# A change to a kernel

A Trainium2 kernel in raw Bass. Each change is traced through the code before it is run; then its result is given, and at the end why.

## The inputs

From the reference program:

~~~python
D_MODEL = 1024
BATCH = 1
SEQ = 256
DEPTH = 2
PLE_DIM = 256
N_MIXERS = 2
D_FF = 2816
FFN_HALF = 0.5
MLA_HEADS = 16
MLA_Q_RANK = 512
MLA_KV_RANK = 256
MLA_NOPE = 64
MLA_ROPE = 32
MLA_V = 64
ROPE_THETA = 10000.0
FOX_HEADS = 16
FOX_HEAD_DIM = 64
Q_BLOCK = 128
EPS = 1e-6
N_MLA_LAYERS = (DEPTH + N_MIXERS - 1) // N_MIXERS
N_FOX_LAYERS = DEPTH // N_MIXERS
DEPTH_2 = 1
CHUNK = 64
CONV_A_GROUPS = 8
CONV_A_GROUP_DIM = D_MODEL // 16
CONV_A_DIM = CONV_A_GROUPS * CONV_A_GROUP_DIM
CONV_A_WIDTH = 3
DN_HEADS = 4
DN_HEAD_DIM = D_MODEL // 8
DN_DIM = DN_HEADS * DN_HEAD_DIM
DN_CONV_WIDTH = 4
MIX_DIM = CONV_A_DIM + DN_DIM
IN_PROJ_DIM = 3 * CONV_A_DIM + 4 * DN_DIM + 2 * DN_HEADS
N_GROUPS = 4
EXPERTS_PER_GROUP = 8
N_EXPERTS = N_GROUPS * EXPERTS_PER_GROUP
TOP_K = 2
EXPERT_FF = D_MODEL // 2
MOE_BLOCK = 128
_drawn_inputs = setup_inputs
def setup_inputs(seed=0):
    out = dict(first_inputs(seed))
    for name, value in second_inputs(seed + 1).items():
        if name != "x":
            out[name + "_2"] = value
    return out
def setup_inputs(seed=0):
    import zlib
    import numpy as np
    out = dict(_drawn_inputs(seed))
    spreads = {}
    factors = {'dn_norm_g_2': 3.085, 'conv_a_norm_g_2': 2.703, 'ffn_norm_g_2': 2.696}
    for name, (base, spread) in spreads.items():
        noise = np.random.default_rng([zlib.crc32(name.encode()), seed]).standard_normal(out[name].shape)
        drawn = base * np.exp(spread * noise) if base else spread * noise
        out[name] = __import__('jax').numpy.asarray(drawn.astype(out[name].dtype))
    for name, factor in factors.items():
        out[name] = (out[name] * factor).astype(out[name].dtype)
    return out
~~~

## The kernel

This version passes the check below. Parts that the changes do not touch are left out, as marked.

~~~python
from contextlib import ExitStack
import numpy as np
import concourse.bass as bass
from concourse import mybir
P = 128
T = 256
D = 1024
KD = D // P
DEPTH = 2
FF = 2816
FFC = FF // P
PLE = 256
EPS = 1e-6
H = 16
QR, KVR, NOPE, ROPE, DV = 512, 256, 64, 32, 64
# ... lines 16 to 18 left out
NE, NG, EPG, EFF = 32, 4, 8, 512
EC = EFF // P
CAP = 32
QUAD = P // CAP
CT = 24
RING = 4
HIGH = 2
MCT = 16
# ... lines 27 to 36 left out
AXX = mybir.AxisListType.X
def chunks_of(tiles):
    return -(-tiles // CT)
def stream_plan():
    sizes = []
    for layer in range(DEPTH):
        sizes.append((f"ffn1_{layer}", FFC + 1))
        if layer == 0:
            sizes += [("mla_in", 3), ("mla_k", 1), ("mla_q", 2), ("mla_v", 1), ("mla_o", chunks_of(64))]
        else:
            sizes += [("fox_qkv", chunks_of(192)), ("fox_o", chunks_of(64))]
        sizes += [(f"ffn2_{layer}", FFC + 1), (f"ple_{layer}", chunks_of(80))]
# ... lines 49 to 54 left out
PLAN, N_CHUNKS = stream_plan()
def last_chunk_of(slot):
    return max(n for n in range(N_CHUNKS) if n % RING == slot)
RING_KB, MOE_KB = CT * P * 4 // 1024, MCT * P * 4 // 1024
def dense_chunks_before(place):
    lo, hi = place * MOE_KB, (place + 1) * MOE_KB
    under = [j for j in range(RING) if j * RING_KB < hi and (j + 1) * RING_KB > lo]
    return max(last_chunk_of(j) for j in under) + 1
_under_ring = sorted(range(6), key=dense_chunks_before)
_early = [place for place in _under_ring if dense_chunks_before(place) <= PLAN["mix_out"]]
# ... lines 65 to 76 left out
for _name, _n in [("mla_in", 4), ("mla_k", 4), ("mla_q", 8), ("mla_v", 4), ("mla_o", 4), ("ple_0", 8),
# ... lines 78 to 86 left out
for _name, _n in [("ffn1_0", FFC + 1), ("ffn2_0", FFC + 1), ("ffn1_1", FFC + 1), ("fox_qkv", chunks_of(192)),
                  ("ffn2_1", FFC + 1)]:
# ... lines 89 to 92 left out
FFNS = ["ffn1_0", "ffn2_0", "ffn1_1", "ffn2_1"]
def held_tiles(n):
    for name in FFNS:
        if n == PLAN[name]:
            return 0, 2 * KD
        if n == PLAN[name] + FFC:
            return 2 * KD, 3 * KD
    return 0, CT
GU = {"ffn1_0": 0, "ffn2_0": FFC, "ffn1_1": 2 * FFC, "ffn2_1": 3 * FFC, "moe": 4 * FFC}
# ... lines 102 to 124 left out
def two_block_kernel(nc, xT, pT, pos, par, weights, experts, out):
    with ExitStack() as ctx:
# ... lines 127 to 135 left out
        ring_lo = rounded_view("ring_lo", [P, RING, CT * P])
        ring = sb("ring", [P, RING, CT * P])
# ... lines 138 to 143 left out
        act_hi = sb("act_hi", [P, 2, T], F32R)
# ... lines 145 to 150 left out
        rstd = sb("rstd", [P, 2, T])
# ... lines 152 to 163 left out
        expg = sb("expg", [P, 2, T])
        gate_r = sb("gate_r", [P, 2, T])
        act_lo = rounded_view("act_lo", [P, 2, T])
# ... lines 167 to 171 left out
        sqh = sb("sqh", [P, 2, 2, T])
# ... lines 173 to 194 left out
        route = sqh[:, :, :, :].rearrange("p a b t -> p (a b t)")[:, 0:2 * 352].rearrange("p (c n) -> p c n", c=2)
# ... lines 196 to 227 left out
        GATE, UP = (B[0], B[2]), (B[1], B[3])
        def high_of(n):
            return high_first if any(n == PLAN[name] for name in FIRST) else high[:, n % HIGH, :]
# ... lines 231 to 243 left out
        slot_in = [sem(f"slot_in{j}") for j in range(RING)]
        ring_free = sem("ring_free")
# ... lines 246 to 253 left out
        high_in, low_in, x_high, x_low, act_parts = (
            sem("high_in"), sem("low_in"), sem("x_high"), sem("x_low"), sem("act_parts"))
# ... lines 256 to 259 left out
        gu_ready, sig_ready, glu_step, act_ready, acc_ready = (
            sem("gu_ready"), sem("sig_ready"), sem("glu_step"), sem("act_ready"), sem("acc_ready"))
# ... lines 262 to 320 left out
        def _(sp):
# ... lines 322 to 324 left out
            for j in range(RING):
                sp.dma_start(ring[:, j, :], weights[j]).then_inc(slot_in[j], 16)
            sp.dma_start(pin[:], pT).then_inc(p_in, 16)
            whole = N_CHUNKS // RING
            with sp.Fori(1, whole) as r:
                for j in range(RING):
                    sp.wait_ge(ring_free, r * RING + (j - RING + 1))
                    sp.dma_start(ring[:, j, :], weights[r * RING + j]).then_inc(slot_in[j], 16)
            for n in range(whole * RING, N_CHUNKS):
                sp.wait_ge(ring_free, n - RING + 1)
                sp.dma_start(ring[:, n % RING, :], weights[n]).then_inc(slot_in[n % RING], 16)
            for n, place in enumerate(MOE_ORDER):
                if place < 6:
                    sp.wait_ge(ring_free, dense_chunks_before(place))
                elif place < 9:
                    sp.wait_ge(ring_free, PLAN["mix_out"])
                elif place < MOE_FIRST - 1:
# ... lines 342 to 350 left out
            with sp.Fori(0, rounds) as r:
# ... lines 352 to 362 left out
        def _(pool):
# ... lines 364 to 371 left out
            st.link(nc.gpsimd.affine_select(out=ident[:], in_=ident[:], compare_op=ALU.not_equal, fill=1.0, base=0,
                                            pattern=[[-1, P]], channel_multiplier=1))
            for i in range(1 - QUAD, QUAD):
                st.link(nc.gpsimd.affine_select(out=stack[:], in_=stack[:], compare_op=ALU.not_equal, fill=1.0,
                                                base=CAP * i, pattern=[[-1, P]], channel_multiplier=1))
            st.link(nc.gpsimd.affine_select(out=upper[:], in_=upper[:], compare_op=ALU.is_ge, fill=0.0, base=0,
                                            pattern=[[1, P]], channel_multiplier=-1))
            st.link(nc.gpsimd.affine_select(out=mask, in_=mask, compare_op=ALU.is_ge, fill=NEG, base=0,
                                            pattern=[[-1, P]], channel_multiplier=1))
            for i in range(7):
# ... lines 382 to 385 left out
                st.link(nc.gpsimd.affine_select(out=up, in_=up, compare_op=ALU.is_ge, fill=0.0, base=0,
                                                pattern=[[-2 * w, P // (2 * w)], [0, w]], channel_multiplier=1))
                st.link(nc.gpsimd.affine_select(out=up, in_=up, compare_op=ALU.is_ge, fill=0.0, base=w - 1,
# ... lines 389 to 397 left out
        def _(pe):
            owed = [0]
            def mm(o, l, r, start, stop, inc=None):
# ... lines 401 to 403 left out
                elif owed[0]:
                    ins.then_inc(ring_free, owed[0])
                    owed[0] = 0
                return ins
            def chunk_in(n):
                pe.wait_ge(slot_in[n % RING], 16 * (n // RING + 1))
            def tile(n, i, c0=0, c1=P):
                return ring[:, n % RING, i * P + c0:i * P + c1]
# ... lines 412 to 415 left out
            def split_tile(n, i, width=1):
                return high_of(n)[:, i * P:(i + width) * P], ring_lo[:, n % RING, i * P:(i + width) * P]
            def split_in(name, c):
                if c or name not in FIRST:
                    pe.wait_ge(low_in, SPLIT_AT[name] + c)
                else:
                    pe.wait_ge(first_low, FIRST[name] + 1)
            def split_x(k, c0=0, c1=T):
                return x_hi[:, k, c0:c1], x_lo[:, k, c0:c1]
            class Tiles:
                def __init__(self, name, split=False):
                    self.at, self.i, self.name, self.split = PLAN[name], 0, name, split
                def next(self, c0=0, c1=P, width=1, hold=False):
                    n, i = self.at + self.i // CT, self.i % CT
                    if self.split:
                        if i == 0:
                            split_in(self.name, self.i // CT)
# ... lines 433 to 437 left out
                    return ring[:, n % RING, i * P + c0:(i + width - 1) * P + c1]
                def used(self):
                    if self.i % CT == 0:
                        owed[0] += 1
                def end(self):
                    if self.i % CT:
                        owed[0] += 1
# ... lines 445 to 460 left out
            def head_sums(g, bank, lhsT):
                pe.wait_ge(hn_sq, g + 1)
                mm(B[bank][:, :], lhsT, sqh[:, g % 2, :, :].rearrange("p a t -> p (a t)"), True, True, hn_sum)
            def gated(name):
                base, gu0, f = PLAN[name], GU[name], FFNS.index(name)
                def product(bank, slot, part, k, inc=None):
                    w_hi, w_lo = split_tile(slot, part * KD + k)
                    mm(bank[:, :].rearrange("p (a t) -> p a t", a=2), w_hi, x_parts[:, :, k, :], k == 0, False)
                    mm(bank[:, 0:T], w_lo, x_hi[:, k, :], False, k == KD - 1, inc)
                def gate_up(slot, par):
                    for part, bank in enumerate((GATE[par], UP[par])):
                        for k in range(KD):
                            product(bank, slot, part, k, gu_ready if part and k == KD - 1 else None)
                def first_gate_up(slot):
                    for k in range(KD):
                        pe.wait_ge(x_low, X_AT[name] + k + 1)
                        if k == KD - 1:
                            late_norm_sums(name)
                        for part, bank in enumerate((GATE[0], UP[0])):
                            product(bank, slot, part, k, gu_ready if part and k == KD - 1 else None)
                def down(slot, par, start, stop):
                    for m in range(KD):
                        inc = (acc_ready if m % 2 else None) if stop else (ring_free if m == KD - 1 else None)
                        three(OUTB[m // 2][:, (m % 2) * T:(m % 2 + 1) * T], split_tile(slot, 2 * KD + m),
                              (act_hi[:, par, :], act_lo[:, par, :]), start and m % 2 == 0, stop, inc)
                chunks0 = SPLIT_AT[name]
                split_in(name, 0)
                first_gate_up(base)
                owed[0] += 1
                split_in(name, 1)
# ... lines 491 to 503 stand in the diff
                owed[0] += 1
            def attention(first, kq, free, entry, closing):
                for i in range(H + 5):
                    free(i)
                    if i == 2:
                        entry()
                    if i == H + 4:
                        closing()
                    if i < H:
                        a = first + i
                        if i >= 2:
                            pe.wait_ge(expd, a - 1)
                        s = B[a % 2]
                        for cols, q0, k1 in ((0, 0, P), (P, P, T)):
                            ql, kl = kq(i, q0, q0 + P, 0, k1)
                            mm(s[:, cols:cols + k1], ql, kl, True, False)
                            mm(s[:, cols + k1 - P:cols + k1], ident_r[:], mask_r[:], False, True,
                               scores if cols else None)
                    if 2 <= i <= H + 1:
                        a = first + i - 2
                        pe.wait_ge(expd, a + 1)
                        for j in range(3):
# ... lines 526 to 588 left out
            latents = PLAN["mla_in"]
            def latent_cols(k, c0, c1):
                n = latents + k // 3
                return ring[:, n % RING, (k % 3) * D + c0:(k % 3) * D + c1]
# ... lines 593 to 603 left out
                       mix_sum if c and j else None)
            def turn(t, src, rows):
                if t >= 4:
                    pe.wait_ge(tp_free, t - 3)
                for j in range(2):
                    for c in range(2):
                        ins = nc.tensor.transpose(B[t % 4][0:rows, j * T + c * P:j * T + (c + 1) * P], src(j, c), ident[:])
                ins.then_inc(tp_ready, 1)
            for k in range(KD):
                if k == 5:
                    pe.wait_ge(lin_free, LIN["mla_in"] + 2)
                    turn(0, lambda j, c: kv_lat[:, c, j * P:(j + 1) * P], P)
                for c in range(2):
                    mm(OUTB[2 + c][:, :], hn[:, k, c * P:(c + 1) * P], latent_cols(k, 0, QR), k == 0, k == KD - 1,
                       lin_ready if k == KD - 1 else None)
                if k % 3 == 2 or k == KD - 1:
                    owed[0] += 1
            def token_units(lin, chunk, i, lat, nk, width, chunks=(0, 1)):
                for c in chunks:
                    bank = bank_free(LIN[lin] + 2 * i + c)
                    for k in range(nk):
                        mm(bank[:, 0:width], oT[:, lat + k, c * P:(c + 1) * P],
                           ring[:, chunk % RING, (i % 2 * nk + k) * width:(i % 2 * nk + k + 1) * width], k == 0,
# ... lines 627 to 638 stand in the diff
                    turn((3 if which else 11) + p, lambda j, c: tokens[:, which, c, 2 * p + j, :], QK)
            pe.wait_ge(tp_free, 3)
            for i in range(4):
                if i % 2 == 0:
                    chunk_in(PLAN["mla_q"] + i // 2)
                token_units("mla_q", PLAN["mla_q"] + i // 2, i, 0, 4, 384)
                if i % 2:
                    owed[0] += 1
                if i < 2:
                    turn_heads(1, 4 * i)
                    turn_heads(1, 4 * i + 2)
                else:
                    turn_heads(0, 2 * (i - 2))
            chunk_in(PLAN["mla_v"])
            token_units("mla_v", PLAN["mla_v"], 0, 4, 2, 512)
            turn_heads(0, 4)
            turn_heads(0, 6)
            token_units("mla_v", PLAN["mla_v"], 1, 4, 2, 512, (0,))
            def mla_free(i):
                if i < 3:
                    pe.wait_ge(tp_free, 17 + i)
                if i == 3:
                    pe.wait_ge(lin_free, LIN["mla_v"] + 4)
            def mla_entry():
                token_units("mla_v", PLAN["mla_v"], 1, 4, 2, 512, (1,))
                owed[0] += 1
# ... lines 665 to 681 left out
            def two_units(i, ks=range(KD)):
                banks = [bank_free(LIN["fox_qkv"] + 2 * i + c) for c in range(2)]
                for k in ks:
                    n, t = divmod(4 * (i * KD + k), CT)
                    if t == 0:
                        split_in("fox_qkv", n)
                    if i == 0:
                        pe.wait_ge(x_low, X_AT["mix_1"] + k + 1)
                    for c in range(2):
                        x, w = split_x(k, c * P, (c + 1) * P), split_tile(PLAN["fox_qkv"] + n, t, 4)
# ... lines 692 to 699 left out
                    if t == CT - 4:
                        owed[0] += 1
# ... lines 702 to 946 left out
            def expert_mm(o, l, r, start, stop, inc=None):
# ... lines 948 to 950 left out
                elif owed_moe[0]:
# ... lines 952 to 965 left out
            def moe_gathered():
# ... lines 967 to 975 left out
                def gate_up(r, x, at):
                    if x % QUAD == 0:
                        pe.wait_ge(gather_act, r + x // QUAD + 1)
                        pe.wait_ge(gather_dve, r + x // QUAD + 1)
                    s0 = CAP * (x % QUAD)
                    for half in range(2):
                        for i in range(2):
                            arrived(r, at + 2 * half + i)
                        for part in range(2):
                            for k in range(4 * half, 4 * half + 4):
                                g = CAP * (k % QUAD)
                                expert_mm(B[part][g:g + CAP, :], gathered[:, k, s0:s0 + CAP],
                                     four_tiles(at, 8 * k + 4 * part), half == 0, half == 1,
                                     ex_gu if part == 1 and k == KD - 1 else None)
                        owed_moe[0] += 2
# ... lines 991 to 1010 left out
                def quad(r, first=False, last=False):
                    for p in range(2):
                        at = 8 + 12 * p
                        more = not last or p == 0
                        if more:
                            gate_up(r, 2 * p + 2, at)
# ... lines 1017 to 1031 left out
                        if more:
                            gate_up(r, 2 * p + 3, at + 6)
# ... lines 1034 to 1043 left out
                gate_up(0, 0, 0)
                turn_parts(0, 0)
                gate_up(0, 1, 4)
# ... lines 1047 to 1049 left out
                with pe.Fori(1, last) as r:
# ... lines 1051 to 1057 left out
            def moe_dense():
# ... lines 1059 to 1082 left out
                def down(r, p, h, at, start=False):
                    pe.wait_ge(act_ready, r * (QUAD * EC) + (2 * p + 2) * EC)
                    for e in range(2):
                        arrived(r, at + e)
                        for m in (2 * h, 2 * h + 1):
                            for o in range(KD):
                                expert_mm(OUTB[o // 2][:, (o % 2) * T:(o % 2 + 1) * T],
                                          four_tiles(at + e, 8 * (m % 2) + o, 1), dense_act(2 * p + e)[:, m, :],
                                          start and e == 0 and m == 0 and o % 2 == 0, True)
                    owed_moe[0] += 2
                def four_experts(r, first=False, last=False):
                    for p in range(2):
# ... lines 1095 to 1098 left out
                        down(r, p, 0, at + (4 if more else 0), first and p == 0)
                        if more:
                            gate(r, 2 * p + 3, at + 6)
                        down(r, p, 1, at + (10 if more else 2))
# ... lines 1103 to 1106 left out
                with pe.Fori(1, NE // QUAD - 1) as r:
# ... lines 1108 to 1111 left out
            assert owed[0] == 0
# ... lines 1113 to 1119 left out
            assert owed[0] <= 1
        @block.scalar
        def _(act_e):
# ... lines 1123 to 1129 left out
            def root(name, dim):
# ... lines 1131 to 1134 left out
                nc.scalar.activation(rstd[:, n % 2, :], lnv[:, n % 2, 0:T], ACT.Exp, scale=-0.5).then_inc(norm_rstd, 1)
# ... lines 1136 to 1138 left out
            def updates(name):
                product = {"ffn2_0": "mla_o", "ffn2_1": "fox_o", "ffn_2": "mix_out"}.get(name)
                if product:
                    return lin_free, lambda i: LIN[product] + i + 1
# ... lines 1143 to 1145 left out
            def pair_squares(first, ready, src):
                for j in range(2):
# ... lines 1148 to 1151 left out
                    nc.scalar.activation(sqh[:, g % 2, :, :].rearrange("p a t -> p (a t)"), src(j), ACT.Square).then_inc(hn_sq, 1)
# ... lines 1153 to 1162 left out
            def high_part(n, reg=0, wait=True, done=high_in):
                act_e.wait_ge(slot_in[n % RING], reg * 16 + 16 * (n // RING + 1))
                if wait:
                    act_e.wait_ge(ring_free, reg * RING + (n - 1))
                lo, hi = held_tiles(n)
                nc.scalar.activation(high_of(n)[:, lo * P:hi * P], ring[:, n % RING, lo * P:hi * P],
                                     ACT.Copy).then_inc(done, 1)
            def first_high_part(name):
                high_part(PLAN[name], wait=False, done=first_high)
# ... lines 1172 to 1182 left out
                return at, count(i)
            def ffn_inputs(name):
                nc.scalar.preload_act_table_set("natural_log")
                for i in range(KD // 2):
                    x_high_pair(name, i)
                    square_pair(i)
                high_part(PLAN[name] + 2, wait=False)
            def dense_ffn(name, follower=None):
                base = PLAN[name]
                root(name, D)
                nc.scalar.preload_act_table_set("silu_and_others")
                def silu_part(c, b, reg=0):
                    act_e.wait_ge(gate_scaled, reg + (GU[name] + c + 1))
                    nc.scalar.activation(expg[:, b, :], gate_r[:, b, :], ACT.Silu).then_inc(sig_ready, 1)
                silu_part(0, 0)
                for j in range(RING):
                    if j:
                        high_part(base + 2 + j)
                    silu_part(1 + j, (1 + j) % 2)
                with act_e.Fori(1, (FFC - 2) // RING) as r:
                    for j in range(RING):
                        high_part(base + 2 + j, reg=r)
# ... lines 1205 to 1212 stand in the diff
                        a = first + i
                        act_e.wait_ge(row_max, a + 1)
                        if i >= 2:
                            act_e.wait_ge(turned, a - 1)
                        for b, (c0, c1) in enumerate(((0, P), (P, 3 * P))):
                            ins = nc.scalar.activation(probs[:, a % 2, c0:c1], B[a % 2][:, c0:c1], ACT.Exp,
                                                       bias=nmax[:, a, b:b + 1], accum_out=psums[:, b, a:a + 1])
                        ins.then_inc(expd, 1)
                    if i >= 8 and i % 4 == 0:
                        four = (i - 8) // 4
                        act_e.wait_ge(o_turned, first // 4 + four + 1)
                        nc.scalar.activation(oT[:, 2 * four:2 * four + 2, :].rearrange("p a t -> p (a t)"),
                                             B[4 + four][:, :], ACT.Copy).then_inc(o_ready, 1)
            def ple(layer, follower, product):
                name = f"ple_{layer}"
                nc.scalar.preload_act_table_set("natural_log")
                for i in range(KD // 2):
                    act_e.wait_ge(*pair_ready(name, i))
                    for k in (2 * i, 2 * i + 1):
                        nc.scalar.activation(oT[:, k, :], h[:, k, :], ACT.Copy, scale=col("g_" + name, k)).then_inc(norm_out, 1)
                for i in range(KD // 2):
                    square_pair(i)
                root(name, D)
                nc.scalar.preload_act_table_set("sigmoid_and_others")
                for m in range(KD):
                    act_e.wait_ge(ple_t, KD * layer + m + 1)
                    nc.scalar.activation(expg[:, m % 2, :], expg[:, m % 2, :], ACT.Sigmoid).then_inc(ple_e, 1)
                    if m == 5:
                        if product in FIRST:
                            first_high_part(product)
                        else:
                            high_part(PLAN[product], wait=False)
                    if m == 7:
                        high_part(PLAN[product] + 1, wait=False)
# ... lines 1247 to 1252 left out
                if product in FIRST:
                    high_part(PLAN[product] + 2, wait=False)
# ... lines 1255 to 1264 left out
            for c in range(1, 3):
                high_part(PLAN["ffn1_0"] + c, wait=False)
# ... lines 1267 to 1294 left out
                ins.then_inc(tp_free, 1)
            def flat_rows(t, lo, n=2, rows=P):
                return t[0:rows, lo:lo + n, :].rearrange("p a t -> p (a t)")
            def heads_out(which, first):
                for p in (first, first + 1):
                    turned_out((3 if which else 11) + p, flat_rows(kT if which else qT, 2 * p, rows=QK),
                               [col("mla_kn") if which else gq[:, 0:1]])
            def head_squares(i):
                lin, n = ("mla_k", 512) if i < 2 else ("mla_q", 384)
                for c in range(2):
                    unit = LIN[lin] + 2 * (i if i < 2 else i - 2) + c
                    act_e.wait_ge(lin_ready, unit + 1)
                    if i >= 2:
                        act_e.wait_ge(head_ss, i - 1)
                    nc.scalar.activation(squared[:, 2 * (i % 2) + c, 0:n], OUTB[unit % 4][:, 0:n],
                                         ACT.Square).then_inc(head_sq, 1)
            def head_roots(i):
                ss, rs = head_stats(i)
                act_e.wait_ge(head_ss, i + 1)
                ln = lnv[:, i % 2, 16:16 + 2 * ss.shape[2]].rearrange("p (c n) -> p c n", c=2)
                st.link(nc.scalar.activation(ln, ss, ACT.Ln, bias=eps_col[:, 0:1], scale=1.0 / QK))
                nc.scalar.activation(rs, ln, ACT.Exp, scale=-0.5).then_inc(head_rs, 1)
            latent_norm(0, B[0:2], KVR)
# ... lines 1318 to 1327 stand in the diff
                if i < 2:
                    heads_out(1, 4 * i)
                head_roots(2 + i)
                if i < 2:
                    heads_out(1, 4 * i + 2)
                else:
                    heads_out(0, 2 * (i - 2))
            heads_out(0, 4)
            heads_out(0, 6)
            attention(0)
            first_high_part("ffn2_0")
            high_part(PLAN["ffn2_0"] + 1, wait=False)
            ffn_inputs("ffn2_0")
            dense_ffn("ffn2_0")
            ple(0, "ffn1_1", "ffn1_1")
            nc.scalar.activation(f_high[:], col("w_f", 0, KD * H), ACT.Copy).then_inc(f_split, 1)
            dense_ffn("ffn1_1", "fox_qkv")
            fox = PLAN["fox_qkv"]
            nc.scalar.preload_act_table_set("natural_log_exp_and_others")
            for i in range(KD // 2):
                x_high_pair("mix_1", i)
            high_part(fox + 1)
            for i in range(KD // 2):
# ... lines 1351 to 1356 left out
            def fox_squares(i):
                for c in range(2):
# ... lines 1359 to 1361 left out
                    nc.scalar.activation(sqh[:, c, :, :].rearrange("p a t -> p (a t)"), OUTB[unit % 4][:, :], ACT.Square,
# ... lines 1363 to 1410 left out
            high_part(PLAN["ffn2_1"] + 1, wait=False)
# ... lines 1412 to 1414 left out
            mix, L = PLAN["mix_in"], LIN["mix_in"]
# ... lines 1416 to 1418 left out
            nc.scalar.activation(rstd[:, 1, :], lnv[:, 1, 0:T], ACT.Exp, scale=-0.5)
# ... lines 1420 to 1476 left out
            for c in range(2):
# ... lines 1478 to 1480 left out
                nc.scalar.activation(sqh[:, g % 2, :, :].rearrange("p a t -> p (a t)").rearrange("p (n t) -> p n t", t=P),
# ... lines 1482 to 1509 left out
            def moe_gathered():
# ... lines 1511 to 1517 left out
                def gate_silu(r, x):
                    act_e.wait_ge(ex_turned, r * QUAD + x + 1)
                    nc.scalar.activation(expg[:, 0, 0:P].rearrange("p (m s) -> p m s", s=CAP), turned_part(0),
# ... lines 1521 to 1540 left out
                with act_e.Fori(0, NE // QUAD - 1) as r:
# ... lines 1542 to 1548 left out
            with act_e.Else():
                with act_e.Fori(0, NE * EC // 2) as r:
                    for j in range(2):
                        act_e.wait_ge(gu_ready, r * 2 + (GU["moe"] + j + 1))
                        nc.scalar.activation(expg[:, j, :], B[j][:, 0:T], ACT.Silu).then_inc(sig_ready, 1)
            residual_norm("final")
        @block.vector
        def _(dve):
            st = Steps(dve, dve_step)
            V = nc.vector
            def norm_apply(name, src, nk, gain, dst):
                n = NORM[name]
                dve.wait_ge(norm_rstd, n + 1)
                for k in range(nk):
                    ins = V.scalar_tensor_tensor(out=dst[:, k, :], in0=src[:, k, :], scalar=col(gain, k),
                                                 in1=rstd[:, n % 2, :], op0=ALU.mult, op1=ALU.mult)
                    ins.then_inc(norm_out, 1)
            def add_residual(bank, i, scale, inc):
                hh = h[:, 2 * i:2 * i + 2, :].rearrange("p a t -> p (a t)")
                ins = V.scalar_tensor_tensor(out=hh, in0=bank[:, :], scalar=scale, in1=hh, op0=ALU.mult, op1=ALU.add)
# ... lines 1569 to 1571 left out
            def low_tiles(n, lo, hi):
                cols = slice(lo * P, hi * P)
                return V.tensor_tensor(ring_lo[:, n % RING, cols], ring[:, n % RING, cols],
                                       high_of(n)[:, cols].bitcast(F32), ALU.subtract)
            def low_part(name, c, reg=0, between=None):
                n = PLAN[name] + c
                dve.wait_ge(high_in, reg * RING + (SPLIT_AT[name] + c))
# ... lines 1579 to 1584 left out
            def first_low_part(name):
                dve.wait_ge(first_high, FIRST[name] + 1)
                low_tiles(PLAN[name], *held_tiles(PLAN[name])).then_inc(first_low, 1)
            def silu_times_up(b, wait_sig, at, reg, gate_row, to):
                dve.wait_ge(sig_ready, wait_sig)
                V.tensor_tensor(gate_r[:, b, :], B[b][:, T:2 * T], expg[:, b, :], ALU.mult).then_inc(glu_step, 1)
                dve.wait_ge(glu_step, reg + (at + 1))
# ... lines 1592 to 1596 left out
                                           in1=x_hi[:, k, :].bitcast(F32), op0=ALU.mult,
                                           op1=ALU.subtract).then_inc(x_low, 1)
            def add_square(name, i):
                dve.wait_ge(norm_sq, SQ_AT[name] + i + 1)
                ins = V.tensor_tensor(h_sq[0], h_sq[0], h_sq[i], ALU.add)
                if i == KD // 2 - 1:
                    ins.then_inc(norm_part, 1)
                else:
                    st.link(ins)
            def add_squares(name):
                for i in range(1, KD // 2):
                    add_square(name, i)
            def dense_ffn(name, follower=None, product=None, between=None):
                f, gu0 = FFNS.index(name), GU[name]
                n = NORM[name]
                if name == "ffn1_0":
                    low_part(name, 1)
                    low_part(name, 2)
                def halves(bank):
                    return bank[:, :].rearrange("p (a t) -> p t a", a=2)
                def scaled_gate(c, b, reg=0):
                    dve.wait_ge(gu_ready, reg + (gu0 + c + 1))
# ... lines 1619 to 1636 stand in the diff
                act_part(0, 0)
                for j in range(RING):
                    if j:
                        low_part(name, 2 + j, 0, lambda: scaled_gate(1 + j, (1 + j) % 2))
                    else:
                        scaled_gate(1, 1)
                    act_part(1 + j, (1 + j) % 2)
                with dve.Fori(1, (FFC - 2) // RING) as r:
                    for j in range(RING):
                        low_part(name, 2 + j, r, lambda: scaled_gate(1 + j, (1 + j) % 2, r * RING))
                        act_part(1 + j, (1 + j) % 2, r * RING)
                if product:
# ... lines 1649 to 1657 stand in the diff
                    if follower and i:
                        x_low_pair(follower, i - 1)
                if follower:
                    x_low_pair(follower, 3)
            def attention(first, entry):
                for i in range(H + 4):
                    if i == 2:
                        entry()
                    if i < H:
                        a = first + i
                        dve.wait_ge(scores, a + 1)
                        for b, (c0, c1) in enumerate(((0, P), (P, 3 * P))):
                            ins = V.tensor_reduce(nmax[:, a, b:b + 1], B[a % 2][:, c0:c1], AXX, ALU.max, negate=True)
                        ins.then_inc(row_max, 1)
                    if 2 <= i <= H + 1:
                        a = first + i - 2
                        dve.wait_ge(turned, a + 1)
                        V.tensor_copy(pT_sb[:, a % 2, :], B[2 + a % 2][:, 0:3 * P]).then_inc(pt_ready, 1)
                    if i >= 7 and i % 4 == 3:
                        four = (i - 7) // 4
                        a = first + 4 * four
                        dve.wait_ge(pv_done, a + 4)
# ... lines 1680 to 1705 left out
            def ple(layer, follower, product, between=None):
# ... lines 1707 to 1709 left out
                for m in range(KD):
# ... lines 1711 to 1713 left out
                    V.tensor_tensor(expg[:, b, :], bank[:, 0:T], rstd[:, NORM[name] % 2, :], ALU.mult).then_inc(ple_t, 1)
                    dve.wait_ge(ple_e, KD * layer + m + 1)
                    V.tensor_tensor(act[:, b, :], bank[:, T:2 * T], expg[:, b, :], ALU.mult).then_inc(lin_free, 1)
                    dve.wait_ge(lin_free, LIN[name] + m + 1)
                    ins = V.tensor_tensor(h[:, m, :], h[:, m, :], act[:, b, :], ALU.add)
# ... lines 1719 to 1726 left out
                    if m == 5:
                        if product in FIRST:
                            first_low_part(product)
                        else:
                            low_part(product, 0)
                x_low_pair(follower, 3)
                add_square(follower, 3)
                low_part(product, 1)
                if product in FIRST:
                    low_part(product, 2)
            def rotate(x, c, s, a, b, out, inc=None):
# ... lines 1738 to 1742 left out
                ins = V.tensor_tensor(out, a, b, ALU.add)
# ... lines 1744 to 1755 left out
            for part in (PI2_A, PI2_B, PI2_C):
                st.link(V.scalar_tensor_tensor(out=ang, in0=turns, scalar=-part, in1=ang, op0=ALU.mult, op1=ALU.add))
# ... lines 1758 to 1767 left out
            def rope_tables():
# ... lines 1769 to 1771 left out
                st.link(V.tensor_scalar(cos, cos, -2.0, 1.0, ALU.mult, ALU.add))
# ... lines 1773 to 1782 left out
            for i in range(1, KD // 2):
                dve.wait_ge(mix_sq, i + 1)
                ins = V.tensor_tensor(sq[:, 0:2, :], sq[:, 0:2, :], sq[:, 2 * i:2 * i + 2, :], ALU.add)
# ... lines 1786 to 1788 left out
            def mean_square(ss, width):
# ... lines 1790 to 1793 left out
                st.done(V.tensor_scalar(v, ss, 1.0 / width, EPS, ALU.mult, ALU.add))
                return v, t
            def sharpened(r, v, t):
                st.link(V.tensor_tensor(t, r, r, ALU.mult))
                st.link(V.tensor_tensor(t, t, v, ALU.mult))
                st.link(V.tensor_scalar(t, t, -0.5, 1.5, ALU.mult, ALU.add))
# ... lines 1800 to 1815 left out
            for c in range(2):
                st.link(V.tensor_tensor(own[:, c, :], pe_tok[:, 0, c, :], pe_tok[:, 0, c, :], ALU.mult))
                st.link(V.tensor_reduce(pe_ss[:, c:c + 1], own[:, c, :], AXX, ALU.add))
# ... lines 1819 to 1829 left out
            for i in range(6):
                is_k = i < 2
                part, n, w = (i, 8, NOPE) if is_k else (i - 2, 4, QK)
                unit = LIN["mla_k" if is_k else "mla_q"] + 2 * part
                mine = tokens[:, 1 if is_k else 0, :, n * part:n * part + n, :]
                ss, rs = head_stats(i)
                for c in range(2):
                    dve.wait_ge(head_sq, 2 * i + c + 1)
                    ins = V.tensor_reduce(ss[:, c, :], squared[:, 2 * (i % 2) + c, 0:n * w].rearrange("p (h e) -> p h e", e=w),
                                          AXX, ALU.add)
                if is_k:
                    st.link(ins)
                    ins = V.tensor_tensor(ss, ss, pe_ss.rearrange("p (c a) -> p c a", a=1).to_broadcast([P, 2, n]), ALU.add)
# ... lines 1843 to 1881 left out
            def fox_heads(i):
                ss, rs = head_stats(i, 8)
                for c in range(2):
                    dve.wait_ge(head_sq, 12 + 2 * i + c + 1)
                    ins = V.tensor_reduce(ss[:, c, :], sqh[:, c, :, :].rearrange("p a (h e) -> p (a h) e", e=64), AXX, ALU.add)
# ... lines 1887 to 1905 left out
            for c in range(2):
                st.done(V.scalar_tensor_tensor(out=zf[:, c * H:(c + 1) * H], in0=B[3][:, c * H:(c + 1) * H],
                                               scalar=mix_r[:, c:c + 1], in1=col("b_f", 0, H), op0=ALU.mult, op1=ALU.add))
# ... lines 1909 to 1945 left out
            rho, rho2 = rstd[:, 1, :], rstd[:, 0, :]
# ... lines 1947 to 1955 left out
            def conv(g, first, count, done=None, between=None):
# ... lines 1957 to 1960 left out
                for tap in range(1, 4):
# ... lines 1962 to 1964 left out
                    for n in tiles:
                        ins = V.scalar_tensor_tensor(out=qkv[:, n, :], in0=qkv_pad[:, n, tap:tap + T],
                                                     scalar=col("dn_conv_w", 12 * tap + n), in1=qkv[:, n, :],
                                                     op0=ALU.mult, op1=ALU.add)
# ... lines 1969 to 1978 left out
            def ba_logits():
# ... lines 1980 to 1984 left out
                st.link(V.tensor_tensor(s3(40), s3(40), rep(col("dt_bias", 0, 4), 2), ALU.add))
# ... lines 1986 to 1991 left out
            st.link(V.scalar_tensor_tensor(out=small[:, 56:64], in0=small[:, 40:48], scalar=0.0, in1=small[:, 80:88],
                                           op0=ALU.max, op1=ALU.add))
# ... lines 1994 to 2047 left out
            def beside(i):
# ... lines 2049 to 2062 left out
                if i == 3:
# ... lines 2064 to 2066 left out
                    for tap in range(1, 3):
                        st.settled()
                        for n in range(4):
                            st.done(V.scalar_tensor_tensor(out=y_a[:, n, :], in0=u_pad[:, n, tap:tap + T],
                                                           scalar=col("conv_a_w", 4 * tap + n), in1=y_a[:, n, :],
                                                           op0=ALU.mult, op1=ALU.add))
# ... lines 2073 to 2125 left out
            for hd in range(4):
                ins = V.scalar_tensor_tensor(out=vb[:, 4 + hd, :], in0=B[1][:, hd * P:(hd + 1) * P],
                                             scalar=small[:, 164 + hd:165 + hd], in1=vb[:, 4 + hd, :], op0=ALU.mult,
                                             op1=ALU.add)
# ... lines 2130 to 2157 left out
            def first_best(x, n, best, tmp, hot):
                st.link(V.tensor_reduce(R(best, 1), R(x, n), AXX, ALU.max))
                st.link(V.tensor_tensor(R(tmp, n), R(x, n), wide(best, n), ALU.is_equal))
                st.link(V.tensor_tensor(R(tmp, n), R(tmp, n), both(col("first_wins", 0, n)), ALU.mult))
                st.link(V.tensor_reduce(R(best + 1, 1), R(tmp, n), AXX, ALU.max))
# ... lines 2163 to 2167 left out
            st.link(V.tensor_scalar(R(52, 4), R(48, 4), -1.0, -NEG, ALU.add, ALU.mult))
            st.link(V.tensor_tensor(R(64, 32).rearrange("p c (g e) -> p c g e", e=EPG), R(4, 32).rearrange("p c (g e) -> p c g e", e=EPG),
                                    R(52, 4).rearrange("p c (g a) -> p c g a", a=1).to_broadcast([P, 2, NG, EPG]), ALU.add))
# ... lines 2171 to 2174 left out
            st.link(V.scalar_tensor_tensor(out=R(224, 32), in0=R(128, 32), scalar=2.0 * NEG, in1=R(64, 32),
                                           op0=ALU.mult, op1=ALU.add))
            first_best(224, 32, 194, 96, 160)
            V.tensor_tensor(R(320, 32), R(128, 32), R(160, 32), ALU.add).then_inc(rt_gate, 1)
            V.tensor_tensor(R(200, 1), R(194, 1), R(192, 1), ALU.subtract).then_inc(rt_max, 1)
            dve.wait_ge(counted, 1)
            st.link(V.tensor_reduce(small[:, 0:1], B[3][:, 2 * NE:3 * NE], AXX, ALU.max))
# ... lines 2182 to 2184 left out
            st.link(V.tensor_scalar(R(0, 32), R(0, 32), -1.0, CAP + 1.0, ALU.mult, ALU.add))
# ... lines 2186 to 2197 left out
            st.link(V.tensor_reduce(R(202, 1), R(44, 4), AXX, ALU.add))
# ... lines 2199 to 2204 left out
            V.tensor_tensor(R(288, 32), R(64, 32), R(96, 32), ALU.add).then_inc(rt_gate, 1)
            def moe_gathered():
# ... lines 2207 to 2221 left out
                def silu_up(r, x):
                    s3_, a3 = (v.rearrange("p (m s) -> p m s", s=CAP) for v in (expg[:, 0, 0:P], slot_act(x)))
# ... lines 2224 to 2262 left out
                with dve.Fori(1, last) as r:
# ... lines 2264 to 2269 left out
            def moe_dense():
# ... lines 2271 to 2275 left out
                def expert(r, x):
                    reg = r * (QUAD * EC)
# ... lines 2278 to 2282 left out
                    for j in range(EC):
                        silu_times_up(j % 2, reg + (GU["moe"] + x * EC + j + 1), 4 * GU["moe"] + x * EC + j, reg,
# ... lines 2285 to 2287 left out
                with dve.Fori(0, NE // QUAD - 1) as r:
# ... lines 2289 to 2308 left out
def _gated(w_gate, w_up, w_down, n):
    gate, up = _tiles(w_gate).reshape(n, KD, P, P), _tiles(w_up).reshape(n, KD, P, P)
    down = w_down.reshape(n, P, KD, P).transpose(0, 2, 1, 3)
    none = np.zeros((1, KD, P, P), gate.dtype)
    parts = [np.concatenate([gate, none]), np.concatenate([up, none]), np.concatenate([none, down])]
    return _chunks(np.concatenate(parts, axis=1).reshape(-1, P, P))
# ... lines 2315 to 2321 left out
def kernel(**inputs):
# ... lines 2323 to 2325 left out
    def ffn(which, layer):
        w = a[f"{which}_w_in"][layer]
        return _gated(w[:, :FF], w[:, FF:], a[f"{which}_w_out"][layer], FFC)
# ... lines 2329 to 2343 left out
    mla_k, mla_v = (by_slices(ukv[:, :, lo:lo + 64].reshape(KVR, -1), 2, 2) for lo in (0, NOPE))
# ... lines 2345 to 2351 left out
    gate_up = np.concatenate([rows_of(a["w_gate_2"][0]), rows_of(a["w_up_2"][0])], axis=2).reshape(NE, 4, MCT, P, P)
    down = rows_of(a["w_down_2"][0]).reshape(NE, 2, MCT, P, P)
    parts = [gate_up[0], gate_up[1]]
    for a_, b_ in ((e, e + 1) for e in range(0, NE, 2)):
        for h in range(2):
            parts += [gate_up[b_ + 1 + h]] if b_ + 1 < NE else []
            parts += [down[a_, h:h + 1], down[b_, h:h + 1]]
    experts = np.ascontiguousarray(np.concatenate(parts).transpose(0, 2, 1, 3)).reshape(MOE_CHUNKS, P, MCT * P)
    weights = np.concatenate([
        ffn("ffn1", 0), mla_in, mla_k, mla_q, mla_v, _chunks(_halved(a["mla_w_o"][0])), ffn("ffn2", 0), ple(0),
# ... lines 2362 to 2415 left out
~~~

## The check

Each version is built for the chip and then run in the instruction-level simulator with its race detector on. The run must end, and the outputs must be finite and agree with the reference within bounds. A version can fail by a data race, a semaphore race, a deadlock, NaN or inf, wrong values, a read of memory that it has not written, or a refusal by the build. The simulator fills memory that was never written with NaN and refuses most reads of bytes that still belong to an earlier tile.

## Change 1, to the kernel above

~~~diff
--- before.py
+++ after.py
@@ -491,13 +491,24 @@
                 gate_up(base + 1, 1)
                 pe.wait_ge(act_parts, gu0 + 1)
                 down(base + 1, 0, True, False)
-                with pe.Fori(0, (FFC - 2) // RING) as r:
+                with pe.Fori(0, (FFC - 2) // RING - 1) as r:
                     for j in range(RING):
                         c = 2 + j
                         pe.wait_ge(low_in, r * RING + (chunks0 + c))
                         gate_up(base + c, c % 2)
                         pe.wait_ge(act_parts, r * RING + (gu0 + c))
                         down(base + c, (c - 1) % 2, False, False)
+                for c in range(FFC - RING, FFC):
+                    split_in(name, c)
+                    gate_up(base + c, c % 2)
+                    if c < FFC - 2:
+                        pe.wait_ge(act_parts, gu0 + c)
+                        down(base + c, (c - 1) % 2, False, False)
+                    elif c == FFC - 2:
+                        pe.wait_ge(act_parts, gu0 + c)
+                for c in range(FFC - 2, FFC):
+                    pe.wait_ge(act_parts, gu0 + c)
+                    down(base + c, (c - 1) % 2, False, False)
                 split_in(name, FFC)
                 pe.wait_ge(act_parts, gu0 + FFC)
                 down(base + FFC, (FFC - 1) % 2, False, True)
@@ -627,12 +638,12 @@
                            k == nk - 1, lin_ready if k == nk - 1 else None)
             pe.wait_ge(tp_free, 1)
             chunk_in(PLAN["mla_k"])
-            token_units("mla_k", PLAN["mla_k"], 0, 4, 2, 512)
+            for i in range(2):
+                token_units("mla_k", PLAN["mla_k"], i, 4, 2, 512)
+            owed[0] += 1
             pe.wait_ge(lin_free, LIN["mla_in"] + 4)
             for i in range(2):
                 turn(1 + i, lambda j, c: q_lat[:, c, (2 * i + j) * P:(2 * i + j + 1) * P], P)
-            token_units("mla_k", PLAN["mla_k"], 1, 4, 2, 512)
-            owed[0] += 1
             def turn_heads(which, first):
                 for p in (first, first + 1):
                     pe.wait_ge(tok_normed, p // 4 + 1 if which else 2 + p // 2 + 1)
@@ -1205,8 +1216,8 @@
                         silu_part(1 + j, (1 + j) % 2, r * RING)
                 if follower:
                     first_high_part(follower)
+                silu_part(FFC - 1, (FFC - 1) % 2)
                 high_part(base + FFC)
-                silu_part(FFC - 1, (FFC - 1) % 2)
             def attention(first):
                 for i in range(H + 5):
                     if i < H:
@@ -1318,10 +1329,10 @@
             turned_out(0, flat_rows(oT, 4), [col("g_kv_lat", j) for j in range(2)])
             latent_norm(1, OUTB[2:4], QR)
             head_squares(0)
+            head_roots(0)
+            head_squares(1)
             for i in range(2):
                 turned_out(1 + i, flat_rows(oT, 2 * i), [col("g_q_lat", 2 * i + j) for j in range(2)])
-            head_roots(0)
-            head_squares(1)
             head_roots(1)
             for i in range(4):
                 head_squares(2 + i)
@@ -1619,18 +1630,21 @@
                     V.tensor_reduce(gate_r[:, b, :], halves(GATE[b]), AXX, ALU.add).then_inc(gate_sum, 1)
                     dve.wait_ge(gate_sum, reg + (gu0 + c + 1))
                     V.tensor_tensor(gate_r[:, b, :], gate_r[:, b, :], rstd[:, n % 2, :], ALU.mult).then_inc(gate_scaled, 1)
-                def act_part(c, b, reg=0):
+                def act_part(c, b, reg=0, down_done=None):
                     i = gu0 + c
-                    V.tensor_reduce(act[:, b, :], halves(UP[b]), AXX, ALU.add).then_inc(glu_step, 1)
+                    product = sqh[:, 0, 0, :] if down_done else act[:, b, :]
+                    V.tensor_reduce(product, halves(UP[b]), AXX, ALU.add).then_inc(glu_step, 1)
                     dve.wait_ge(glu_step, reg * 4 + (4 * i + 1))
-                    V.tensor_tensor(act[:, b, :], act[:, b, :], rstd[:, n % 2, :], ALU.mult).then_inc(glu_step, 1)
+                    V.tensor_tensor(product, product, rstd[:, n % 2, :], ALU.mult).then_inc(glu_step, 1)
                     dve.wait_ge(sig_ready, reg + (i + 1))
                     dve.wait_ge(glu_step, reg * 4 + (4 * i + 2))
-                    V.tensor_tensor(act[:, b, :], act[:, b, :], expg[:, b, :], ALU.mult).then_inc(glu_step, 1)
+                    V.tensor_tensor(product, product, expg[:, b, :], ALU.mult).then_inc(glu_step, 1)
                     dve.wait_ge(glu_step, reg * 4 + (4 * i + 3))
-                    V.tensor_copy(act_hi[:, b, :], act[:, b, :]).then_inc(glu_step, 1)
+                    if down_done:
+                        dve.wait_ge(ring_free, down_done)
+                    V.tensor_copy(act_hi[:, b, :], product).then_inc(glu_step, 1)
                     dve.wait_ge(glu_step, reg * 4 + (4 * i + 4))
-                    V.tensor_tensor(act_lo[:, b, :], act[:, b, :], act_hi[:, b, :].bitcast(F32),
+                    V.tensor_tensor(act_lo[:, b, :], product, act_hi[:, b, :].bitcast(F32),
                                     ALU.subtract).then_inc(act_parts, 1)
                 dve.wait_ge(norm_rstd, n + 1)
                 scaled_gate(0, 0)
@@ -1649,9 +1663,9 @@
                     first_low_part(product)
                 if between:
                     between()
+                scaled_gate(FFC - 1, (FFC - 1) % 2)
+                act_part(FFC - 1, (FFC - 1) % 2, down_done=PLAN[name] + FFC - 1)
                 low_part(name, FFC)
-                scaled_gate(FFC - 1, (FFC - 1) % 2)
-                act_part(FFC - 1, (FFC - 1) % 2)
                 for i in range(4):
                     dve.wait_ge(acc_ready, 4 * f + i + 1)
                     add_residual(OUTB[i], i, 0.5, h_ready)
~~~

### Trace

1. The diff, in order.
 - PE `gated`: the loop shrinks from 5 trips to 4. Chunks 18..21 are unrolled, and `down` for 20 moves behind `gate_up` 21. Touches B[0..3], OUTB, `low_in`, `act_parts`, `ring_free`.
 - PE MLA: `token_units("mla_k", …)` for i=0 and 1 both run before turns 1 and 2. Touches OUTB, `lin_free`, `lin_ready`, `owed`.
 - ACT `dense_ffn`: `silu_part(21)` moves ahead of `high_part(base + 22)`. Touches `expg[1]`, `high`, `sig_ready`, `high_in`.
 - ACT MLA: `head_roots(0)` and `head_squares(1)` move ahead of `turned_out` 1 and 2. Touches `squared`, `lnv`, `head_sq`, `head_rs`.
 - DVE `act_part`: with `down_done`, the product lives in `sqh[:, 0, 0, :]`, with a `ring_free` wait before `act_hi`.
 - DVE `dense_ffn`: scale and act of chunk 21 move ahead of `low_part(name, 22)`.

2. PE coverage. FFC = 22, so the loop runs r = 0..3 and c = 2..5, 6..9, 10..13, 14..17. The unrolled part has `gate_up` at 18, 19, 20, 21. `down` is issued at 1, 2..17, 18, 19, then 20, 21, 22. The parities are `(c - 1) % 2`: 19 gives 0 (act 18), 20 gives 1 (act 19), 21 gives 0 (act 20), 22 gives 1 (act 21). Each is done once. `split_in(name, c)` waits `SPLIT_AT[name] + c`, the value that `r * RING + (chunks0 + c)` gave. Start is only at chunk 1 and stop only at 22. Coverage closes.

3. PSUM reuse. Does `gate_up(base + 21, 1)` overwrite GATE[1]/UP[1] while DVE reads chunk 19? At c = 20 the `elif` waits `act_parts` gu0+20, which means chunks 0..19 are finished. `gate_up(base + 20, 0)` needs chunk 18 finished, and c = 19 waited gu0+19. While chunk 21 is written to B[2]'s and B[3]'s side, DVE reads B[0] and B[1]. `GATE, UP = (B[0], B[2]), (B[1], B[3])` closes it.

4. Activations. `down(base + 20, 1)` now comes after `gate_up` 21, so `gu_ready` of 21 no longer proves that `act_hi[1]` and `act_lo[1]` of chunk 19 were consumed. The new code waits `ring_free` ≥ PLAN[name]+21. The count: chunk base is returned through `owed`, base+1..base+19 by their `down`, and `down(base + 20)` raises the count to base+21 on m = 7. All increments are on PE, and the Trainium skill states that matmuls complete in program order, so the value base+21 means the last read of chunk 19's parts is over. The first write of `act_hi[1]` follows that wait, and `act_lo` follows `act_hi`. The three earlier results go to `sqh`, so even if `act` and `act_lo` share bytes (the definition of `act` is left out) nothing there is written early.

5. Is `sqh[:, 0, 0, :]` legal and idle? `sb("sqh", [P, 2, 2, T])` gives a [P, T] view, built like `rstd` without F32R. `halves` reduces to [P, T], so shapes match. The reduce writes every byte before the multiply reads it, with the `glu_step` waits 4i+1..4i+4 kept. The earlier reads of squares in it are DVE's own `tensor_reduce` in `fox_heads`, before ffn2_1, and DVE waits `head_ss` for them; the PE sums over `sqh` in `head_sums` come only after the last dense FFN. Later ACT writers of squares follow residual updates: `act_parts` 22 → `down` 22 → `acc_ready` → `add_residual` → `h_ready`. The `act_lo` subtraction that last reads `sqh` carries that `act_parts`. Whatever `between` runs comes before this use on the same queue, and DVE's wait on `gate_sum` in `scaled_gate` covers its accesses; its bodies are left out, so a value kept in `sqh` is not ruled out.

6. Can DVE's wait on `down(base + 20)` close a cycle? That `down` needs `gate_up` 21 and `act_parts` gu0+20. `gate_up` 21 needs low part 21. DVE's last loop trip is r = 4, j = 3: 2+3+16 = 21, issued before `act_part(20)`. Its high part waits `ring_free` base+20, met by `down(base + 19)`, issued before `gate_up(20)`. `act_parts` gu0+20 is chunk 19, already past. No edge leads back to chunk 21's act.

7. ACT order at the tail. `silu_part(21)` waits `gate_scaled` gu0+22. DVE now reaches `scaled_gate(21)` without `low_part` 22, so ACT not having made high part 22 blocks nothing. Before it, `first_high_part(follower)` needs chunk base+23, whose load waits `ring_free` base+20: met by `down(base + 19)`. Next `high_part(base + 22)` waits `ring_free` base+21, which is `down(base + 20)`. It overwrites the high slot of base+20, whose last reader is exactly that `down`. Chunk 21 sits in the other slot and is still held for `down(base + 21)`. DVE `low_part` 22 writes `ring_lo` slot (base+22)%4, last used by base+18. Order of `high_in` is unchanged. PE waits for low 22 only after `down(base + 21)`, which needs chunk 20's act, so this closes.

8. MLA banks. LIN["mla_in"] is listed first with 4 units, so mla_k units are 4..7. Head squares read `OUTB[unit % 4]`, so units 6 and 7 land in OUTB[2] and OUTB[3], the q-latent banks. Formerly the wait for `lin_free` ≥ 4 stood before them; now only `bank_free(6)` and `bank_free(7)` do. Its body is left out, but it is called with the unit number, and units 4 apart share a bank, so it has to cover unit 2 and unit 3. The turns of `q_lat` keep their own wait for 4. No removed line guarded `oT[4:6]`: `tp_free` ≥ 1 still precedes.

9. MLA cycle check. PE units 6 and 7 need DVE to release the q latents, which need `latent_norm(1)`, ahead of everything moved on ACT. `head_roots(0)` needs `head_ss` 1, which DVE makes from `head_squares(0)`. `head_squares(1)` needs `lin_ready` of units 6 and 7, now issued before turns 1 and 2, so ACT not having emptied those turns does not hold PE. Then `turned_out` 1, 2 match `turn` 1, 2. Had only ACT been moved, `head_squares(1)` would still only wait on PE, whose turns 1 and 2 have no `tp_free` wait (t < 4).

10. MLA buffers. `head_squares(1)` fills `squared[:, 2:4]`, while DVE reads `squared[:, 0:2]` for i = 0: disjoint. `lnv` rows are i % 2. `squared` and `tokens` may now be written before `q_lat` is transposed. If either lay over `q_lat` that would be a race; their placements are left out, and no printed line shows overlap. `turned_out` 1 and 2 write `oT[0:4]`, while mla_k reads `oT[4:6]`.

11. `owed`. The extra 1 is set before turns 1 and 2, but transposes call `nc.tensor.transpose` directly, not `mm`. It is carried to the first plain `mm` of mla_q, as before. Chunk mla_q's load needs a count that does not include it (n-3), so it cannot stall.

12. Weighing. No printed line leads to a fault. The riskiest new access is DVE's write of `act_hi[1]` and `act_lo[1]` for chunk 21, with chunk 19's `down` delayed; `dve.wait_ge(ring_free, down_done)` with value base+21 closes it. What remains open is hidden placement of `squared`, `tokens` and `q_lat`, and the body of `bank_free`. The forecast is a pass.

Verdict before the run: it passes the check (chance of passing: 84 in 100).

### Result

The version passed the check.

## Why change 1 passed

A near version failed with a data race:

~~~text
RaceCondition: Single-core race (core 0)
WRITE(sb_act) without proper synchronization with prior op READ(sb_act_lo) which is PE instruction #1179, but this WRITE is only synchronized with PE instructions through #1162.
Prior Instruction I-969 :  PE Matmult out=[dt.float32@bank6_set+256:[[512, 128], [1, 256]]] in=[dt.float32r@sb_act_lo_set+256:[[512, 128], [1, 256]], dt.float32r@sb_high_set+2688:[[6144, 128], [1, 128]]] start_tensor_calc=False stop_tensor_calc=False tile_size=(128, 128) tile_position=(0, 0) 
[cut]
~~~

From that version to this one:

~~~diff
--- before.py
+++ after.py
@@ -1633,16 +1633,17 @@
                 def act_part(c, b, reg=0, down_done=None):
                     i = gu0 + c
-                    V.tensor_reduce(act[:, b, :], halves(UP[b]), AXX, ALU.add).then_inc(glu_step, 1)
+                    product = sqh[:, 0, 0, :] if down_done else act[:, b, :]
+                    V.tensor_reduce(product, halves(UP[b]), AXX, ALU.add).then_inc(glu_step, 1)
                     dve.wait_ge(glu_step, reg * 4 + (4 * i + 1))
-                    V.tensor_tensor(act[:, b, :], act[:, b, :], rstd[:, n % 2, :], ALU.mult).then_inc(glu_step, 1)
+                    V.tensor_tensor(product, product, rstd[:, n % 2, :], ALU.mult).then_inc(glu_step, 1)
                     dve.wait_ge(sig_ready, reg + (i + 1))
                     dve.wait_ge(glu_step, reg * 4 + (4 * i + 2))
-                    V.tensor_tensor(act[:, b, :], act[:, b, :], expg[:, b, :], ALU.mult).then_inc(glu_step, 1)
+                    V.tensor_tensor(product, product, expg[:, b, :], ALU.mult).then_inc(glu_step, 1)
                     dve.wait_ge(glu_step, reg * 4 + (4 * i + 3))
                     if down_done:
                         dve.wait_ge(ring_free, down_done)
-                    V.tensor_copy(act_hi[:, b, :], act[:, b, :]).then_inc(glu_step, 1)
+                    V.tensor_copy(act_hi[:, b, :], product).then_inc(glu_step, 1)
                     dve.wait_ge(glu_step, reg * 4 + (4 * i + 4))
-                    V.tensor_tensor(act_lo[:, b, :], act[:, b, :], act_hi[:, b, :].bitcast(F32),
+                    V.tensor_tensor(act_lo[:, b, :], product, act_hi[:, b, :].bitcast(F32),
                                     ALU.subtract).then_inc(act_parts, 1)
                 dve.wait_ge(norm_rstd, n + 1)
~~~

The risky place is the activation of chunk 21 in `dense_ffn`. The change moves `down(base + 20, 1)` behind `gate_up(base + 21, 1)`, so the `gu_ready` that DVE meets for chunk 21 no longer shows that chunk 19's parts in `act_hi[:, 1, :]` and `act_lo[:, 1, :]` have been read.

Two lines keep it right. `dve.wait_ge(ring_free, down_done)`, with the value PLAN[name] + 21, holds the write of `act_hi` and then of `act_lo` until that `down` has returned its chunk. `product = sqh[:, 0, 0, :] if down_done else act[:, b, :]` keeps the three results made before that wait out of `act`.

The near version had the wait but still reduced into `act[:, b, :]` ahead of it. Its message names a WRITE of `sb_act` against a PE READ of `sb_act_lo`, the matmul reading `sb_act_lo_set+256`, half 1. So `act` and `act_lo` share bytes; the message shows this, as the definition of `act` is left out. DVE was ordered with PE only through #1162, while the read is #1179. Chunk 19's `down` is the likely reader. In the kernel before the change, that `down` stood before `gate_up` 21 on PE, so the wait on `gu_ready` covered it.

On a chip. No chip run of this version is shown, and a pass in the simulator leaves that open.

The trace in hindsight. The forecast was right. Step 4 decided it: it found the `ring_free` wait of base+21 and the move of the early results to `sqh`. It left open whether "`act` and `act_lo` share bytes"; the near version's message settles that they do.

The count in step 7 for `first_high_part(follower)` holds: chunk base+23 is loaded after `ring_free` ≥ base+23-4+1 = base+20, and the count is met by `down(base + 19)`. 

Steps 8 and 10 rested on left-out lines, the body of `bank_free` and the placement of `squared`, `tokens` and `q_lat`; step 5 rested on the unseen `between` bodies. The pass shows no fault there in the simulator.

To carry over. When a consumer is moved behind a later producer on its queue, check every write that relied on the later producer's semaphore to prove the consumer done. Include writes to a scratch buffer that may share bytes with the consumer's operand, and place the new wait or a separate buffer ahead of the first such write.
